# A change to a kernel

A Trainium2 kernel in Tile. Each change is traced through the code before it is run; then its result is given, and at the end why.

## The inputs

From the reference program:

~~~python
D_MODEL = 1024
BATCH = 1
SEQ = 128
DEPTH = 2
DEC_BATCH = 1
DEC_SEQ = 256
PAST_LEN = 128
GRID_W = 64
N_BRANCH = 4
BRANCH_W = 256
RET_HEADS = 4
RET_DK = 64
RET_DV = 64
S5_GROUPS = 16
S5_GROUP_CH = 16
S5_STATE = 64
GLA_HEADS = 4
GLA_DK = 32
GLA_DV = 64
GLA_RANK = 16
GLA_TAU = 16.0
NA_HEADS = 4
NA_DH = 64
NA_WIN_H = 8
NA_WIN_W = 16
D_FF = 4 * D_MODEL
CHUNK = 64
QBLOCK = 128
ROPE_BASE = 10000.0
EPS = 1e-6
IN_SIZES = (RET_HEADS * RET_DK, RET_HEADS * RET_DK, RET_HEADS * RET_DV, RET_HEADS * RET_DV,
            S5_GROUPS * S5_GROUP_CH,
            GLA_HEADS * GLA_DK, GLA_HEADS * GLA_DK, GLA_HEADS * GLA_DV, GLA_HEADS * GLA_DV, 2 * GLA_RANK,
            NA_HEADS * NA_DH, NA_HEADS * NA_DH, NA_HEADS * NA_DH)
D_IN = sum(IN_SIZES)
kernel_name = 'hybrid_diffusion_gated_branch_step'
_first_inputs = setup_inputs
_narrow_inputs = setup_inputs
~~~

The reference program's inputs, by name, type and shape:

~~~text
x_prompt: float32 [1, 128, 1024]
x_sample: float32 [1, 256, 1024]
c: float32 [1, 1024]
cache_na_k: float32 [1, 2, 128, 4, 64]
cache_na_v: float32 [1, 2, 128, 4, 64]
state_ret: float32 [1, 2, 2, 4, 64, 64]
state_s5: float32 [1, 2, 2, 16, 64, 2]
state_gla: float32 [1, 2, 2, 4, 32, 64]
c_ctx: float32 [1024]
w_ada: float32 [2, 1024, 6144]
b_ada: float32 [2, 6144]
g_norm: float32 [2, 4, 1024]
w_in: float32 [2, 1024, 2848]
ret_log_decay: float32 [2, 2, 4]
ret_gn: float32 [2, 256]
s5_lambda_re: float32 [2, 2, 16, 64]
s5_lambda_im: float32 [2, 2, 16, 64]
s5_log_dt: float32 [2, 2, 16]
s5_b_re: float32 [2, 2, 16, 64, 16]
s5_b_im: float32 [2, 2, 16, 64, 16]
s5_c_re: float32 [2, 2, 16, 16, 64]
s5_c_im: float32 [2, 2, 16, 16, 64]
s5_d: float32 [2, 256]
s5_w_glu: float32 [2, 256, 512]
s5_b_glu: float32 [2, 512]
gla_w_gate: float32 [2, 2, 16, 128]
gla_b_gate: float32 [2, 2, 128]
gla_gn: float32 [2, 256]
na_rpb: float32 [2, 4, 15, 31]
w_branch: float32 [2, 4, 256, 1024]
w_merge: float32 [2, 1024, 4096]
b_merge: float32 [2, 4096]
w_out: float32 [2, 1024, 1024]
w_mlp1: float32 [2, 1024, 4096]
w_mlp2: float32 [2, 4096, 1024]
~~~

## The kernel

This version passes the check below. Parts that the changes do not touch are left out, as marked.

~~~python
import math
from contextlib import ExitStack, contextmanager, nullcontext
from itertools import chain
import numpy as np
import concourse.bacc as bacc
import concourse.bass as bass
from concourse import bass_utils, mybir
from concourse.tile import TileContext
F32 = mybir.dt.float32
F32R = mybir.dt.float32r
I32 = mybir.dt.int32
U8 = mybir.dt.uint8
AF = mybir.ActivationFunctionType
ALU = mybir.AluOpType
ADD, SUB, MUL = ALU.add, ALU.subtract, ALU.mult
D = 1024
NCTX = 128
NLAT = 256
T = NCTX + NLAT
DEPTH = 2
KT = D // 128
FF = 4096
EPS = 1e-6
G = 16
NB = T // 8
GRID_W = 64
_OFF = np.cumsum([0, 256, 256, 256, 256, 256, 128, 128, 256, 256, 32, 256, 256, 256])
O_RQ, O_RK, O_RV, O_RG, O_SU, O_GQ, O_GK, O_GV, O_GG, O_GLR, O_NQ, O_NK, O_NV = [int(o) for o in _OFF[:13]]
PR_BG = 300
PR_NORM = 400
RES_POOL = (3, 5, 7)
LOW_POOL = (2, 4)
OUT_ORDER = (0, 2, 1, 3, 5, 4, 6, 7)
OUT_POOL = (2, 5)
NORM_ORDER = "r0 r1 r3 r5 r7 c0 c1 r2 f0 c2 f1 r4 c3 f2 c4 f3 c5 f4 r6 c6 f5 c7 f6 f7".split()
NW = 3
NPRE = 3
NRAW = 2
C_GN, C_BADA, C_BMRG, C_BGLU, C_RGN, C_GGN, C_GB, C_RLC, C_RLB = 0, 32, 80, 112, 116, 118, 120, 122, 126
NCOL = 134
class Kernel:
    def __init__(self, ctx, tc, d):
        self.tc, self.nc, self.d = tc, tc.nc, d
        ent = ctx.enter_context
        self.sb = ent(tc.tile_pool(name="sb", bufs=1))
        self.ps = ent(tc.tile_pool(name="ps", bufs=1, space=bass.MemoryType.PSUM))
        self.n = 0
        self.stream = []
        self.loaded = []
        self.raws = []
        self.after = {}
        self.jobs = []
        self.out = [None] * 4
    def tile(self, tag, shape, dt=F32, bufs=1):
        self.n += 1
        return self.sb.tile(list(shape), dt, tag=tag, name=f"{tag}_{self.n}", bufs=bufs)
    def c1(self, shape=(128, T), dt=F32):
        return self.tile("c1", shape, dt, 5)
    def c3(self, shape, dt=F32):
        return self.tile("c3", shape, dt, 3)
    def g1(self, shape=(128, T), dt=F32):
        return self.tile("g1", shape, dt, 2)
    def g3(self, shape, dt=F32):
        return self.tile("g3", shape, dt, 3)
    def r3(self, shape, dt=F32):
        return self.tile("r3", shape, dt, 2)
    def mid(self, shape, dt=F32):
        return self.tile("mid", shape, dt, 3)
    def sm(self, shape, dt=F32):
        return self.tile("sm", shape, dt, 9)
    def few(self, n, dt=F32):
        return self.tile("few", [128, n], dt, 9)
    def row(self, tag, dt=F32, shape=(128, 8, T)):
        return self.tile(tag, shape, dt, 1)
    def psum(self, tag, shape, bufs):
        self.n += 1
        return self.ps.tile(list(shape), F32, tag=tag, name=f"{tag}_{self.n}", bufs=bufs)
    def mmps(self, n=T, p=128):
        return self.psum("mm", [p, n], 3)
    def xps(self, n=512, p=128):
        return self.psum("mx", [p, n], 3)
    def yps(self, n=512, p=128):
        return self.psum("my", [p, n], 2)
    def split(self, hi, lo, src):
        self.nc.scalar.copy(hi, src)
        self.nc.vector.tensor_tensor(lo, src, hi.bitcast(F32), op=SUB)
    def queue(self, aps):
        self.stream += list(aps)
    def prefetch(self, n):
        nc = self.nc
        while len(self.loaded) < n and (self.stream or self.raws):
            self.load_raw()
            raw = self.raws.pop(0)
            cols = raw.shape[-1]
            wh = self.tile("wh", [128, 1024], F32R, NW)
            wl = self.tile("wl", [128, 1024], F32R, NW)
            self.split(wh[:, :cols], wl[:, :cols], raw)
            self.loaded.append((wh, wl))
            self.load_raw()
    def load_raw(self):
        while self.stream and len(self.raws) < NRAW:
            ap = self.stream.pop(0)
            raw = self.tile("wf", [128, 1024], bufs=NRAW)[:, :ap.shape[-1]]
            self.nc.sync.dma_start(raw, ap)
            self.raws.append(raw)
    def next_w(self, ahead=True):
        self.prefetch(NPRE if ahead else 1)
        self.step()
        return self.loaded.pop(0)
    def start(self, job, rate=1, later=0):
        self.jobs.append([job, rate, later])
        return job
    def piece(self, j):
        traced = self.traced()
        n = len(traced)
        self.tc.cur_priority += j[2]
        more = next(j[0], self) is not self
        self.tc.cur_priority -= j[2]
        for i in traced[n:] if j[2] else ():
            if self.after.get(i.engine):
                self.no_sync(i, self.after[i.engine])
        if not more:
            self.jobs.remove(j)
        return more
    def step(self):
        for j in list(self.jobs):
            for _ in range(j[1]):
                if not self.piece(j):
                    break
    def finish(self, *jobs):
        while any(not jobs or j[0] in jobs for j in self.jobs):
            for j in list(self.jobs):
                if not jobs or j[0] in jobs:
                    self.piece(j)
    def mm3(self, out, lh, ll, rh, rl, start, stop):
        mm = self.nc.tensor.matmul
        mm(out, lh, rh, start=start, stop=False)
        mm(out, lh, rl, start=False, stop=False)
        mm(out, ll, rh, start=False, stop=stop)
    def gemm_a(self, out, xs, start=True, stop=True, m=128, ahead=True):
        wh, wl = self.next_w(ahead)
        for k, (xh, xl) in enumerate(xs):
            self.mm3(out, wh[:, k * m:(k + 1) * m], wl[:, k * m:(k + 1) * m], xh, xl,
                     start and k == 0, stop and k == len(xs) - 1)
    def gemm_first(self, xs):
        ps = [self.mmps() for _ in range(3)]
        w = [self.next_w() for _ in range(3)]
        for k, (xh, xl) in enumerate(xs):
            for p, (wh, wl) in zip(ps, w):
                ws = slice(k * 128, (k + 1) * 128)
                self.mm3(p, wh[:, ws], wl[:, ws], xh, xl, k == 0, k == len(xs) - 1)
        return ps
    def load(self, tag, name, shape, dt=F32, eng=None):
        t = self.tile(tag, shape, dt)
        (eng or self.nc.gpsimd).dma_start(t, self.d[name])
        return t
    def constants(self):
        nc = self.nc
        self.ident = self.load("ident", "c_ident", [128, 128], eng=nc.sync)
        self.ones = self.tile("ones", [128, 128])
        nc.vector.memset(self.ones, 1.0)
        self.negh = self.tile("negh", [128, 12])
        nc.vector.memset(self.negh, -0.5)
    def constants_late(self):
        nc = self.nc
        self.cent = self.load("cent", "c_cent", [128, 128], eng=nc.sync)
        self.perm = self.load("perm", "c_perm", [128, 128], eng=nc.sync)
        self.bones = self.load("bones", "c_bones", [128, 2], eng=nc.sync)
        gm = self.mid([128, 5, 32])
        nc.sync.dma_start(gm, self.d["c_gmask"])
        self.gmask = self.tile("gmask", [128, 5, 32], U8)
        nc.scalar.copy(self.gmask, gm)
    def exp_acc(self, out, x, n):
        v = self.nc.vector
        kf, r, p, ki = self.sm([128, n]), self.sm([128, n]), self.sm([128, n]), self.sm([128, n], I32)
        v.tensor_scalar(kf, x, 1.0 / math.log(2.0), 12582912.0, op0=MUL, op1=ADD)
        v.tensor_scalar(kf, kf, 12582912.0, -126.0, op0=SUB, op1=ALU.max)
        v.tensor_scalar(kf, kf, 127.0, None, op0=ALU.min)
        v.scalar_tensor_tensor(r, kf, -0.693359375, x, op0=MUL, op1=ADD)
        v.scalar_tensor_tensor(r, kf, 2.12194440e-4, r, op0=MUL, op1=ADD)
        cs = [1.0 / math.factorial(i) for i in range(9)]
        v.tensor_scalar(p, r, cs[8], cs[7], op0=MUL, op1=ADD)
        for i in range(6, -1, -1):
            v.tensor_tensor(p, p, r, op=MUL)
            v.tensor_scalar(p, p, cs[i], None, op0=ADD)
        v.tensor_scalar(ki, kf, 127.0, 8388608.0, op0=ADD, op1=MUL)
        v.tensor_tensor(out, p, ki.bitcast(F32), op=MUL)
    def cmul(self, eng, ore, oim, are, aim, bre, bim, shape, tmp, conj=False):
        p, q = tmp(shape), tmp(shape)
        eng.tensor_tensor(ore, are, bre, op=MUL)
        eng.tensor_tensor(p, aim, bim, op=MUL)
        eng.tensor_tensor(oim, are, bim, op=MUL)
        eng.tensor_tensor(q, aim, bre, op=MUL)
        eng.tensor_tensor(ore, ore, p, op=ADD if conj else SUB)
        eng.tensor_tensor(oim, oim, q, op=SUB if conj else ADD)
    def s5_setup(self):
        nc = self.nc
        v = nc.vector
        n = 16 * DEPTH
        sh = [128, n]
        prm = self.s5prm
        lre, lim, ldt = prm[:, 0], prm[:, 1], prm[:, 2]
        self.s5_x0 = prm[:, 3:5]
        dt, xr, xi, e = (self.sm(sh) for _ in range(4))
        self.exp_acc(dt, ldt, n)
        v.tensor_tensor(xr, lre, dt, op=MUL)
        v.tensor_tensor(xi, lim, dt, op=MUL)
        self.exp_acc(e, xr, n)
        q, r, r2, s, co, s2 = (self.sm(sh) for _ in range(6))
        v.tensor_scalar(q, xi, 1.0 / (2 * math.pi), 12582912.0, op0=MUL, op1=ADD)
        v.tensor_scalar(q, q, 12582912.0, None, op0=SUB)
        c1, c2 = 6.28125, 1.93500518798828125e-3
        v.scalar_tensor_tensor(r, q, -c1, xi, op0=MUL, op1=ADD)
        v.scalar_tensor_tensor(r, q, -c2, r, op0=MUL, op1=ADD)
        v.scalar_tensor_tensor(r, q, -(2 * math.pi - c1 - c2), r, op0=MUL, op1=ADD)
        v.tensor_scalar(r, r, 0.25, None, op0=MUL)
        v.tensor_tensor(r2, r, r, op=MUL)
        f = math.factorial
        v.tensor_scalar(s, r2, -1.0 / f(11), 1.0 / f(9), op0=MUL, op1=ADD)
        for k, sg in ((7, -1), (5, 1), (3, -1), (1, 1)):
            v.tensor_tensor(s, s, r2, op=MUL)
            v.tensor_scalar(s, s, sg / f(k), None, op0=ADD)
        v.tensor_tensor(s, s, r, op=MUL)
        v.tensor_scalar(co, r2, 1.0 / f(12), -1.0 / f(10), op0=MUL, op1=ADD)
        for k, sg in ((8, 1), (6, -1), (4, 1), (2, -1), (0, 1)):
            v.tensor_tensor(co, co, r2, op=MUL)
            v.tensor_scalar(co, co, sg / f(k), None, op0=ADD)
        for _ in range(2):
            v.tensor_tensor(s2, s, s, op=MUL)
            v.scalar_tensor_tensor(s, s, 2.0, co, op0=MUL, op1=MUL)
            v.tensor_scalar(co, s2, -2.0, 1.0, op0=MUL, op1=ADD)
        pa = self.c3([128, 2, n, 9])
        v.memset(pa[:, 0, :, 0:1], 1.0)
        v.memset(pa[:, 1, :, 0:1], 0.0)
        v.tensor_tensor(pa[:, 0, :, 1], e, co, op=MUL)
        v.tensor_tensor(pa[:, 1, :, 1], e, s, op=MUL)
        for a, cnt in ((1, 1), (2, 2), (4, 4)):
            sh3 = [128, n, cnt]
            self.cmul(v, pa[:, 0, :, a + 1:a + 1 + cnt], pa[:, 1, :, a + 1:a + 1 + cnt],
                      pa[:, 0, :, 1:1 + cnt], pa[:, 1, :, 1:1 + cnt],
                      pa[:, 0, :, a:a + 1].to_broadcast(sh3), pa[:, 1, :, a:a + 1].to_broadcast(sh3), sh3, self.c1)
        nr, den, d2, a1 = (self.sm(sh) for _ in range(4))
        v.tensor_scalar(nr, pa[:, 0, :, 1], -1.0, None, op0=ADD)
        v.tensor_tensor(den, lre, lre, op=MUL)
        v.tensor_tensor(d2, lim, lim, op=MUL)
        v.tensor_tensor(den, den, d2, op=ADD)
        v.reciprocal(den, den)
        ni = pa[:, 1, :, 1]
        coef = self.tile("s5coef", [128, 2, n])
        v.tensor_tensor(a1, nr, lre, op=MUL)
        v.tensor_tensor(d2, ni, lim, op=MUL)
        v.tensor_tensor(a1, a1, d2, op=ADD)
        v.tensor_tensor(coef[:, 0], a1, den, op=MUL)
        v.tensor_tensor(a1, ni, lre, op=MUL)
        v.tensor_tensor(d2, nr, lim, op=MUL)
        v.tensor_tensor(a1, a1, d2, op=SUB)
        v.tensor_tensor(coef[:, 1], a1, den, op=MUL)
        mu = self.tile("s5mu", [128, 2, 2, n])
        v.tensor_copy(mu[:, 0, 0], pa[:, 0, :, 8])
        v.tensor_copy(mu[:, 0, 1], pa[:, 0, :, 8])
        v.tensor_scalar(mu[:, 1, 0], pa[:, 1, :, 8], -1.0, None, op0=MUL)
        v.tensor_copy(mu[:, 1, 1], pa[:, 1, :, 8])
        pw = self.tile("s5pw", [128, 2, n, 9])
        pv = self.tile("s5pv", [128, 2, n, 8])
        for l in range(DEPTH):
            f0 = slice(l * 16, l * 16 + 8)
            b0 = slice(l * 16 + 8, l * 16 + 16)
            for ri in range(2):
                sg = 1.0 - 2.0 * ri
                nc.scalar.mul(pw[:, ri, f0, :], pa[:, ri, f0, :], sg)
                nc.scalar.mul(pw[:, ri, b0, :], pa[:, ri, b0, ::-1], sg)
                nc.scalar.copy(pv[:, ri, f0, :], pa[:, ri, f0, 7::-1])
                nc.scalar.copy(pv[:, ri, b0, :], pa[:, ri, b0, 0:8])
        self.s5_coef, self.s5_mu, self.s5_pw, self.s5_pv = coef, mu, pw, pv
    def s5_part(self, l, c):
        a, dr = divmod(c, 2)
        o = dr * 8 + 2 * a
        return slice(o, o + 2), slice(l * 16 + o, l * 16 + o + 2)
    def s5_tables(self, l):
        nc, d = self.nc, self.d
        ls = slice(l * 16, l * 16 + 16)
        bc = self.mid([128, 2, 2, 16, 16])
        nc.sync.dma_start(bc, d["s5_bc"][l])
        bb = self.c3([128, 2, 16, 16])
        sh = [128, 16, 16]
        self.cmul(nc.vector, bb[:, 0], bb[:, 1], bc[:, 0, 0], bc[:, 0, 1],
                  self.s5_coef[:, 0, ls].unsqueeze(2).to_broadcast(sh),
                  self.s5_coef[:, 1, ls].unsqueeze(2).to_broadcast(sh), sh, self.c1)
        bbd = self.mid([128, 2, 16, 2, 16])
        nc.gpsimd.memset(bbd, 0.0)
        for par in range(2):
            r = slice(64 * par, 64 * par + 64)
            nc.scalar.copy(bbd[r, :, :, par, :], bb[r])
        return self.s5_write(l, bb), self.s5_readout(l, bc, bbd)
    def s5_write(self, l, bb):
        nc, d = self.nc, self.d
        prev = None
        for c in range(9):
            if c < 8:
                dp, ldp = self.s5_part(l, c)
                sh = [128, 2, 8, 16]
                vv = self.g3([128, 2, 2, 8, 16])
                self.cmul(nc.vector, vv[:, 0], vv[:, 1],
                          bb[:, 0, dp].unsqueeze(2).to_broadcast(sh), bb[:, 1, dp].unsqueeze(2).to_broadcast(sh),
                          self.s5_pv[:, 0, ldp].unsqueeze(3).to_broadcast(sh),
                          self.s5_pv[:, 1, ldp].unsqueeze(3).to_broadcast(sh), sh, self.c1)
            if prev is not None:
                a, dr = divmod(c - 1, 2)
                vt = self.mid([128, 2, 2, 128])
                ps = self.xps()
                for ri in range(2):
                    for j in range(2):
                        o = (2 * ri + j) * 128
                        nc.tensor.transpose(ps[:, o:o + 128], prev[:, ri, j].rearrange("p k h -> p (k h)"), self.ident)
                nc.scalar.copy(vt, ps.rearrange("p (r j n) -> p r j n", r=2, j=2))
                nc.sync.dma_start(d["s5_vt"][l, a, :, :, dr], vt)
            prev = vv
            yield
    def s5_readout(self, l, bc, bbd):
        nc, d = self.nc, self.d
        dg = self.tile("dg", [128, 2, 16])
        nc.sync.dma_start(dg, d["s5_dd"][l])
        strip = self.c3([128, 2, 240])
        prev = None
        for c in range(9):
            if c < 8:
                a, dr = divmod(c, 2)
                dp, ldp = self.s5_part(l, c)
                sh = [128, 2, 9, 16]
                w = (self.g3 if l else self.r3)([128, 2, 2, 9, 16])
                self.cmul(nc.gpsimd, w[:, 0], w[:, 1],
                          bc[:, 1, 0, dp].unsqueeze(2).to_broadcast(sh), bc[:, 1, 1, dp].unsqueeze(2).to_broadcast(sh),
                          self.s5_pw[:, 0, ldp].unsqueeze(3).to_broadcast(sh),
                          self.s5_pw[:, 1, ldp].unsqueeze(3).to_broadcast(sh), sh, self.g1, conj=True)
                nc.sync.dma_start(d["s5_w"][l, a, :, :, dr], w[:, :, :, 1 - dr:9 - dr].rearrange("p r j a h -> p r j (a h)"))
            if prev is not None:
                a, dr = divmod(c - 1, 2)
                half = a // 2
                ps = self.xps()
                for j in range(2):
                    pp = (2 * a + j) % 4
                    o = ps[32 * pp:32 * pp + 32]
                    lo, n = ((0, 128), (16, 128))[dr]
                    for ri in range(2):
                        lh = bbd[:, ri, 8 * dr + 2 * a + j].rearrange("p a h -> p (a h)")
                        nc.tensor.matmul(o[:, 0:128], lh, prev[:, ri, j].rearrange("p a h -> p (a h)")[:, lo:lo + n],
                                         start=ri == 0, stop=ri == 1, tile_position=(0, 32 * pp))
                r = slice(64 * (a % 2), 64 * (a % 2) + 64)
                if dr == 0:
                    nc.scalar.copy(strip[r, half, 112:240], ps[r, 0:128])
                else:
                    nc.scalar.copy(strip[r, half, 0:112], ps[r, 0:112])
                    nc.vector.tensor_tensor(strip[r, half, 112:128], strip[r, half, 112:128], ps[r, 112:128], op=ADD)
                    nc.vector.tensor_tensor(strip[r, half, 112:128], strip[r, half, 112:128], dg[r, half], op=ADD)
            prev = w
            yield
        nc.sync.dma_start(d["s5_strip"][l].rearrange("(a p) n -> p a n", p=128), strip)
    def silu_c(self):
        nc = self.nc
        self.cb = [self.tile("fa", [128, D]), self.tile("fb", [128, 1536])[:, 0:D]]
        for g in range(2):
            cb, th = self.cb[g], self.mid([128, D])
            nc.sync.dma_start(cb, self.d["c2"][g:g + 1, :].to_broadcast([128, D]))
            nc.scalar.activation(th, cb, AF.Tanh, scale=0.5)
            nc.vector.scalar_tensor_tensor(cb, th, 1.0, cb, op0=ADD, op1=MUL)
    def layer_cols(self, l):
        cols = self.tile("cols", [128, NCOL], bufs=2)
        self.nc.sync.dma_start(cols, self.d["cols"][l])
        mod = self.tile("mod", [128, 48, 2], bufs=2)
        return cols, mod
    def ada_col(self, w, mod, n, turn):
        nc = self.nc
        for g in range(2):
            o = mod[:, n, g:g + 1]
            j = self.mid([128, D])
            if (turn + g) % 3 < 2:
                nc.vector.scalar_tensor_tensor(j, w, 0.5, self.cb[g], op0=MUL, op1=MUL, accum_out=o)
            else:
                nc.gpsimd.tensor_tensor(j, w, self.cb[g], op=MUL)
                nc.scalar.activation(j, j, AF.Copy, scale=0.5, accum_out=o)
    def ada(self, l, cm, first, count):
        nc = self.nc
        cols, mod = cm
        for n in range(first, first + count):
            w = self.r3([128, D])
            nc.sync.dma_start(w, self.d["w_ada"][l, n])
            self.ada_col(w, mod, n, 2 * n)
            yield
        fs = slice(first, first + count)
        b = cols[:, C_BADA + first:C_BADA + first + count].unsqueeze(2).to_broadcast([128, count, 2])
        nc.vector.tensor_tensor(mod[:, fs], mod[:, fs], b, op=ADD)
    def ada_start(self, cm):
        nc, d = self.nc, self.d
        cols, mod = cm
        cs = self.tile("fb", [128, 1536])[:, 0:256].rearrange("p (k m) -> p k m", k=8)
        nc.vector.memset(cs, 0.0)
        nc.scalar.activation(cs[:, :, 0:2], self.c2t, AF.Tanh, scale=0.5)
        nc.vector.scalar_tensor_tensor(cs[:, :, 0:2], cs[:, :, 0:2], 1.0, self.c2t, op0=ADD, op1=MUL)
        ps = self.yps()
        rows = [self.row(t, shape=(128, 3072)) for t in ("rA", "rB", "rC", "rD", "hh", "hl")]
        for b in range(0, 32, 2):
            k, j = divmod(b, 4)
            w = rows[b // 6][:, b % 6 * 512:b % 6 * 512 + 1024]
            nc.sync.dma_start(w, d["w_ada0"][k, :, j * 512:(j + 2) * 512])
            for i in range(2):
                r = slice(32 * (j + i), 32 * (j + i) + 32)
                nc.tensor.matmul(ps[r], cs[:, k], w[:, i * 512:(i + 1) * 512],
                                 start=k == 0, stop=k == KT - 1, tile_position=(0, 32 * (j + i)))
        with self.first():
            res = self.tile("fa", [128, D])[:, 0:512]
            nc.scalar.copy(res, ps)
            pt = self.yps()
            for i in range(4):
                nc.tensor.transpose(pt[:, i * 128:(i + 1) * 128], res[:, i * 128:(i + 1) * 128], self.ident)
            b = cols[:, C_BADA:C_BADA + 16].rearrange("p (j i) -> p j i", i=4)
            for g in range(2):
                nc.vector.scalar_tensor_tensor(mod[:, 0:16, g].rearrange("p (j i) -> p j i", i=4),
                                               pt.rearrange("p (i j r) -> p j i r", i=4, j=4)[:, :, :, g], 0.5, b,
                                               op0=MUL, op1=ADD)
    def mod_scale(self, tag, part, gn, plus1, half):
        v = self.nc.vector
        o = self.tile(tag, [128, 8, 2], bufs=2)
        gb = self.cols[:, C_GN + 8 * gn:C_GN + 8 * gn + 8].unsqueeze(2).to_broadcast([128, 8, 2])
        with self.first():
            v.scalar_tensor_tensor(o, self.mod[:, 8 * part:8 * part + 8], 1.0 if plus1 else 0.0, gb, op0=ADD, op1=MUL)
            if half:
                v.tensor_scalar(o, o, 0.5, None, op0=MUL)
        return o
    def colsum(self, ps, sq, first, last):
        for i in range(3):
            self.nc.tensor.matmul(ps[:, i:i + 1], sq[:, i * 128:(i + 1) * 128], self.ones[:, 0:1],
                                  start=first and i == 0, stop=last and i == 2)
    def rstd(self, src):
        r = self.few(3)
        self.nc.gpsimd.tensor_tensor(r, src, self.negh[:, 0:3], op=ALU.pow)
        return r
    def spread(self, r):
        out = self.xps()
        for i in range(3):
            self.nc.tensor.matmul(out[:, i * 128:(i + 1) * 128], r[:, i:i + 1].to_broadcast([128, 128]), self.ident,
                                  start=True, stop=True)
        return out[:, 0:T]
    def first(self):
        return self.tc.high_priority(PR_NORM)
    def no_sync(self, i, before):
        info = mybir.DependencyInfo(mybir.DependencyClass.NoSync, mybir.DependencyReason.DATA)
        self.tc.add_manual_dep(i, before, info, reason="order")
    def traced(self):
        return self.nc.cur_bb.bb.instructions
    @contextmanager
    def in_order(self):
        traced = self.traced()
        n = len(traced)
        yield
        last = {self.nc.vector.engine: None, self.nc.scalar.engine: None, self.nc.gpsimd.engine: None}
        for i in traced[n:]:
            if i.engine in last:
                if last[i.engine]:
                    self.no_sync(i, last[i.engine])
                last[i.engine] = i.name
        self.after = last
    def tally(self, a, k, src, scale, gm, more):
        nc = self.nc
        end = k == KT - 1
        o = 0 if k == 0 else 3
        late = k >= KT - 2
        nc.scalar.activation(a[:, o], src, AF.Square, scale=scale)
        gm()
        if more:
            g = self.m[:, k]
            (nc.vector if late else nc.gpsimd).tensor_tensor(a[:, o + 1], self.x[:, k], g, op=MUL)
            nc.scalar.activation(a[:, o + 2], g, AF.Square)
        n = 3 if more else 1
        if 0 < k < KT - 1:
            for i in range(n):
                (nc.gpsimd if i == 1 and not late else nc.vector).tensor_tensor(a[:, i], a[:, i], a[:, 3 + i], op=ADD)
        if k == KT - 2:
            self.tot = [self.xps()] + ([self.yps(), self.yps()] if more else [])
            with self.first():
                for i in range(n):
                    self.colsum(self.tot[i], a[:, i], True, False)
        if end:
            for i in range(n):
                self.colsum(self.tot[i], a[:, 3 + i], False, True)
    def norm_first(self, x, tmp):
        nc = self.nc
        ps = self.xps()
        for k in range(KT):
            nc.scalar.activation(tmp[:, k], x[:, k], AF.Square)
            if k:
                nc.vector.tensor_tensor(tmp[:, 0], tmp[:, 0], tmp[:, k], op=ADD)
        self.colsum(ps, tmp[:, 0], True, True)
        self.ms = self.tile("ms", [128, 3], bufs=2)
        nc.vector.tensor_scalar(self.ms, ps[:, 0:3], 1.0 / D, None, op0=MUL)
        v = self.few(3)
        nc.vector.tensor_scalar(v, self.ms, EPS, None, op0=ADD)
        return self.spread(self.rstd(v))
    def add_residual(self, k, e):
        e.tensor_tensor(self.m[:, k], self.m[:, k], self.rb1[e is self.nc.vector], op=MUL)
        e.tensor_tensor(self.x[:, k], self.x[:, k], self.m[:, k], op=ADD)
    def residual(self, more=True):
        nc = self.nc
        v = nc.vector
        v1 = self.few(3)
        v.tensor_scalar(v1, self.tot[0][:, 0:3], 1.0 / D, EPS, op0=MUL, op1=ADD)
        r1 = self.rstd(v1)
        rb = self.spread(r1)
        self.rb1 = [self.c1(), rb]
        self.prefetch(NPRE)
        nc.scalar.copy(self.rb1[0], rb)
        if not more:
            return None
        q, ms, v2 = self.few(3), self.tile("ms", [128, 3], bufs=2), self.few(3)
        v.tensor_tensor(q, self.tot[2][:, 0:3], r1, op=MUL)
        v.scalar_tensor_tensor(q, self.tot[1][:, 0:3], 2.0, q, op0=MUL, op1=ADD)
        v.tensor_tensor(q, q, r1, op=MUL)
        v.scalar_tensor_tensor(ms, q, 1.0 / D, self.ms, op0=MUL, op1=ADD)
        v.tensor_scalar(v2, ms, 0.0, EPS, op0=ALU.max, op1=ADD)
        self.ms = ms
        return self.spread(self.rstd(v2))
    def apply_norm(self, rb, scale, shift, more=True):
        nc = self.nc
        V, P, A = nc.vector, nc.gpsimd, nc.scalar
        u = self.m
        hh, hl = self.row("hh", F32R), self.row("hl", F32R)
        def c(k):
            V.tensor_tensor(u[:, k], self.x[:, k], rb, op=MUL)
            for g, cs in ((0, slice(0, NCTX)), (1, slice(NCTX, T))):
                if k:
                    A.activation(u[:, k, cs], u[:, k, cs], AF.Identity, bias=shift[:, k, g:g + 1],
                                 scale=scale[:, k, g:g + 1])
                else:
                    V.tensor_scalar(u[:, k, cs], u[:, k, cs], scale[:, k, g:g + 1], shift[:, k, g:g + 1],
                                    op0=MUL, op1=ADD)
            (A.copy if k else V.tensor_copy)(hh[:, k], u[:, k])
        def f(k):
            (P if k in LOW_POOL else V).tensor_tensor(hl[:, k], u[:, k], hh[:, k].bitcast(F32), op=SUB)
        def r(k):
            if more:
                self.add_residual(k, P if k in RES_POOL else V)
        for j in NORM_ORDER:
            {"r": r, "c": c, "f": f}[j[0]](int(j[1]))
        return [(hh[:, k], hl[:, k]) for k in range(KT)]
    def gate_silu(self, o, hs):
        nc = self.nc
        for i in range(2):
            ps = self.mmps()
            self.gemm_a(ps, hs)
            th = self.c1()
            nc.scalar.activation(th, ps, AF.Tanh, scale=0.5)
            nc.vector.scalar_tensor_tensor(o[:, i], th, 1.0, ps, op0=ADD, op1=MUL)
    def gemm_v(self, o, hs):
        nc = self.nc
        ps = [self.mmps(256) for _ in range(3)]
        for half in range(2):
            wh, wl = self.next_w()
            for i in range(3):
                cs = slice(i * 128, (i + 1) * 128)
                for kk in range(4):
                    k = half * 4 + kk
                    hh, hl = hs[k]
                    ws = slice(kk * 256, (kk + 1) * 256)
                    self.mm3(ps[i], hh[:, cs], hl[:, cs], wh[:, ws], wl[:, ws], k == 0, k == 7)
        for i in range(3):
            nc.scalar.copy(o[:, i], ps[i])
    def put_branches(self):
        self.brh, self.brl = self.row("rE", F32R), self.row("rX", F32R)
        for br in (1, 3, 0, 2):
            for i in range(2):
                self.split(self.brh[:, 2 * br + i], self.brl[:, 2 * br + i], self.out[br][:, i])
    def head_norm(self, o, gate, gn):
        nc = self.nc
        vps = self.xps()
        for i in range(2):
            ps = self.xps()
            nc.tensor.matmul(ps[:, 0:T], self.cent, o[:, i], start=True, stop=True)
            sq = self.c1()
            nc.scalar.activation(sq, ps[:, 0:T], AF.Square)
            nc.vector.tensor_copy(o[:, i], ps[:, 0:T])
            for j in range(3):
                nc.tensor.matmul(vps[:, i * 6 + 2 * j:i * 6 + 2 * j + 2], sq[:, j * 128:(j + 1) * 128], self.bones,
                                 start=True, stop=True)
        r = self.few(12)
        nc.vector.tensor_scalar(r, vps[:, 0:12], EPS, None, op0=ADD)
        nc.gpsimd.tensor_tensor(r, r, self.negh, op=ALU.pow)
        for i in range(2):
            ps = self.xps()
            for j in range(3):
                for par in range(2):
                    c = i * 6 + 2 * j + par
                    nc.tensor.matmul(ps[64 * par:64 * par + 64, j * 128:(j + 1) * 128], r[:, c:c + 1].to_broadcast([128, 64]),
                                     self.ident, start=True, stop=True)
            nc.vector.tensor_tensor(o[:, i], o[:, i], ps[:, 0:T], op=MUL)
            nc.vector.scalar_tensor_tensor(o[:, i], o[:, i], gn[:, i:i + 1], gate[:, i], op0=MUL, op1=MUL)
    def s5_in(self, l, hs):
        nc, d = self.nc, self.d
        first = self.gemm_first(hs)
        for half in range(2):
            ps = first[half]
            su = self.c1([128, 8, NB])
            nc.scalar.copy(su.rearrange("p k c -> p c k"), ps.rearrange("p (c k) -> p c k", k=8))
            nc.sync.dma_start(d["s5_u"][l, half * 128:(half + 1) * 128], su.rearrange("p k c -> p (k c)"))
        self.u8 = self.tile("u8", [128, G, NB])
        src = d["s5_u"][l].rearrange("(g h) (k c) -> k h g c", h=16, k=8)
        for k in range(8):
            nc.sync.dma_start(self.u8[16 * k:16 * k + 16], src[k])
        return first[2]
    def s5_read(self, l):
        nc, d, g = self.nc, self.d, self.nc.gpsimd
        vx = self.row("rC", shape=(128, 2, 2, 16, NB))
        vs, xs = vx[:, 0], vx[:, 1]
        for a in range(4):
            vt = self.mid([128, 2, 2, 2, 128])
            nc.sync.dma_start(vt, d["s5_vt"][l, a])
            ps = self.xps()
            pv = ps[:, 0:8 * NB].rearrange("p (j d r c) -> p j d r c", j=2, d=2, r=2)
            for j in range(2):
                for dr in range(2):
                    for ri in range(2):
                        for par in range(2):
                            r = slice(64 * par, 64 * par + 64)
                            nc.tensor.matmul(pv[r, j, dr, ri], vt[:, ri, dr, j, r], self.u8[:, 4 * a + 2 * j + par],
                                             start=True, stop=True)
            for ri in range(2):
                f0, b0 = slice(2 * a, 2 * a + 2), slice(8 + 2 * a, 10 + 2 * a)
                nc.scalar.copy(vs[:, ri, f0], pv[:, :, 0, ri])
                nc.scalar.copy(vs[:, ri, b0, 0:16], pv[:, :, 1, ri, 15::-1])
                nc.scalar.copy(vs[:, ri, b0, 16:48], pv[:, :, 1, ri, 47:15:-1])
            yield
        self.s5_vx = vx
    def s5_scan(self, l):
# ... lines 632 to 666 left out
    def s5_out(self, l):
# ... lines 668 to 671 left out
        for pp in range(2):
            mk = self.mid([128, 8, 128])
            for k in range(8):
                nc.sync.dma_start(mk[16 * k:16 * k + 16], ksrc[:, 8 * pp:8 * pp + 8, (7 - k) * 16:(7 - k) * 16 + 128])
            ps = self.yps()
            for aa in range(2):
                w = self.mid([128, 2, 2, 2, 128])
                nc.sync.dma_start(w, d["s5_w"][l, 2 * pp + aa])
                for j in range(2):
# ... lines 681 to 704 left out
        for a in range(2):
            nc.scalar.mul(ge[:, a].rearrange("p (c k) -> p k c", k=8), u[:, a].rearrange("p (k c) -> p k c", k=8), 0.5)
        wg = self.mid([128, 2, 512])
        nc.sync.dma_start(wg, d["w_glu"][l])
        for i in range(2):
# ... lines 710 to 736 left out
        ps = self.mmps()
        self.gemm_a(ps, hs)
        nc.scalar.mul(self.gq, ps, 32 ** -0.5)
        ps = self.mmps()
        self.gemm_a(ps, hs)
        nc.scalar.copy(self.gk, ps)
        ps = self.mmps(T, 32)
        self.gemm_a(ps, hs, m=32)
# ... lines 745 to 756 left out
        rs = self.g3([128, 774])
# ... lines 758 to 763 left out
    def gla_mix(self, l):
        nc = self.nc
        V, P, A = nc.vector, nc.gpsimd, nc.scalar
# ... lines 767 to 773 left out
        def grams(ps, kx, i, w, flip):
            for b in range(128 // w):
                o = i * 128 + w * (b ^ flip)
                nc.tensor.matmul(ps[w * b:w * b + w], kx[:, i * 128 + w * b:i * 128 + w * b + w], qbd[:, :, o:o + w],
                                 start=True, stop=True, tile_position=(0, w * b))
# ... lines 779 to 797 left out
        ps = self.xps()
# ... lines 799 to 844 left out
        tot = self.tile("tot", [128, 2])
# ... lines 846 to 912 left out
    def ret_mix(self, l):
        nc = self.nc
        V, A = nc.vector, nc.scalar
        v, q, k = self.rv, self.rq, self.rk
        rs = self.tile("rs", [128, 768])
# ... lines 918 to 978 left out
    def na_in(self, l, hs, nq0):
        nc = self.nc
        self.ft = self.row("rE", shape=(128, 3072))
        self.nk = self.tile("fa", [128, 2, 512])
        fb = self.tile("fb", [128, 1536])
# ... lines 984 to 987 left out
        ps = self.mmps()
# ... lines 989 to 997 left out
    def na_mix(self, l):
        nc = self.nc
        V, A = nc.vector, nc.scalar
# ... lines 1001 to 1040 left out
    def gates(self, tag, j, hs):
        nc = self.nc
        gt = self.row(tag)
        for e in range(2):
            for n in range(4):
                ps = self.mmps()
                self.gemm_a(ps, hs)
                c = n * 8 + 2 * j + e
                nc.scalar.activation(gt[:, e * 4 + n], ps, AF.Tanh, scale=0.5, bias=self.bmrg_h[:, c:c + 1])
        return gt
# ... lines 1051 to 1066 left out
    def gains(self, k, src, gain):
        for g, cs in ((0, slice(0, NCTX)), (1, slice(NCTX, T))):
            self.nc.scalar.activation(self.m[:, k, cs], src[:, cs], AF.Copy, scale=gain[:, k, g:g + 1])
# ... lines 1070 to 1108 left out
        g1 = self.mod_scale("mg1", 2, 1, False, True)
# ... lines 1110 to 1121 left out
    def mlp_up(self, half, hs):
# ... lines 1123 to 1126 left out
        for i in range(16):
            if first:
                ps = first.pop(0)
            else:
                ps = self.mmps()
                self.gemm_a(ps, hs)
            rl, sq = self.c1(), self.c1()
            nc.scalar.activation(rl, ps, AF.Relu)
            nc.scalar.activation(sq, rl, AF.Square)
            self.split(hh[i][0], hh[i][1], sq)
        return hh
    def mlp_down(self, half, hh, norm):
# ... lines 1139 to 1169 left out
    def norm(self, l, part):
        self.cols, self.mod = self.cm[l]
        return (self.mod_scale(f"ma{part}", part + 1, 2 * part // 3, True, False), self.mod[:, 8 * part:8 * part + 8])
# ... lines 1173 to 1193 left out
    def _half(self, tag, c, n):
        o = self.tile(tag, [128, n], bufs=2)
        self.nc.vector.tensor_scalar(o, self.cols[:, c:c + n], 0.5, None, op0=MUL)
        return o
    def weights(self, l):
        d = self.d
        out = list(d["w_in"][l, i] for i in range(22))
        out = out[0:2] + out[8:14] + out[2:4] + [d["w_glr"][l]] + out[4:8] + out[14:]
        mrg = [d["w_merge"][l, i] for i in range(32)]
        br = [d["w_branch"][l, i] for i in range(8)]
        out += mrg[0:16] + br[0:2] + mrg[16:24] + br[2:4] + mrg[24:32] + br[4:8]
        out += [d["w_out"][l, i] for i in range(8)]
        for half in range(2):
            out += [d["w_mlp1"][l, half * 16 + i] for i in range(16)]
            out += [d["w_mlp2"][l, half, k, s] for k in range(8) for s in range(2)]
        return out
# ... lines 1210 to 1244 left out
def body(tc, d):
    with ExitStack() as ctx:
        dram = ctx.enter_context(tc.tile_pool(name="dram", bufs=1, space=bass.MemoryType.DRAM))
        for k, s in SCRATCH.items():
            d[k] = dram.tile(list(s), F32, tag=k, name=k)
        Kernel(ctx, tc, d).run()
def _blocks(w):
    k, n = w.shape
    return np.ascontiguousarray(w.reshape(k // 128, 128, n // 128, 128).transpose(2, 1, 0, 3)).reshape(n // 128, 128, k)
# ... lines 1254 to 1283 left out
def _bias_index():
    t = np.arange(NLAT)
    r, c = t // GRID_W, t % GRID_W
    cs = np.clip(c - 8, 0, GRID_W - 16)
    ok = (c[None] >= cs[:, None]) & (c[None] < cs[:, None] + 16)
    ri = r[None] - r[:, None] + 7
    ci = np.clip(c[None] - c[:, None] + 15, 0, 30)
    return np.where(ok, ri * 31 + ci, 15 * 31)
def layout(i):
# ... lines 1293 to 1299 left out
    L = DEPTH
    def colz(v):
        return v.reshape(-1, 128).T
# ... lines 1303 to 1317 left out
    def tok(w):
        return w.reshape(2, 4, 128, 256).transpose(0, 2, 1, 3).reshape(2, 128, 1024)
    def wi(l, o, n):
        return i["w_in"][l][:, o:o + n]
# ... lines 1322 to 1343 left out
    def st(v):
        return v.reshape(L, 2, 8, 2, 64).transpose(3, 4, 0, 1, 2).reshape(128, L * 16)
# ... lines 1346 to 1376 left out
OUTS = {
# ... lines 1378 to 1380 left out
SCRATCH = {
# ... lines 1382 to 1384 left out
def unlayout(r):
    y = r["o_x"].reshape(D, T).T
    nk = r["o_nk"].transpose(0, 3, 2, 1).reshape(DEPTH, NCTX, 4, 64)
    nv = r["o_nv"].reshape(DEPTH, NCTX, 4, 64)
    ret = r["o_ret"].reshape(DEPTH, 2, 64, 2, 2, 64).transpose(0, 4, 3, 1, 2, 5).reshape(DEPTH, 2, 4, 64, 64)
    s5 = r["o_s5"].reshape(DEPTH, 2, 64, 2, 2, 8).transpose(0, 4, 5, 1, 2, 3).reshape(DEPTH, 2, 16, 64, 2)
    gl = r["o_gla"].reshape(DEPTH, 2, 4, 32, 4, 64)
    gl = np.stack([gl[:, :, h, :, h] for h in range(4)], 2)
    c = np.ascontiguousarray
    return (c(y[None, :NCTX]), c(y[None, NCTX:]), c(nk[None]), c(nv[None]), c(ret[None]), c(s5[None]), c(gl[None]))
def kernel(**inputs):
# ... lines 1396 to 1398 left out
    for k, v in a.items():
        d[k] = nc.dram_tensor(k, list(v.shape), mybir.dt.from_np(v.dtype), kind="ExternalInput").ap()
    for k, s in OUTS.items():
        d[k] = nc.dram_tensor(k, list(s), F32, kind="ExternalOutput").ap()
# ... lines 1403 to 1409 left out
~~~

## The check

Each version is built for the chip and then run in the instruction-level simulator with its race detector on. The run must end, and the outputs must be finite and agree with the reference within bounds. A version can fail by a data race, a semaphore race, a deadlock, NaN or inf, wrong values, a read of memory that it has not written, or a refusal by the build. The simulator fills memory that was never written with NaN and refuses most reads of bytes that still belong to an earlier tile. Tile gives a tile its slot at its first write; tiles of one tag take their slots in the order in which the code first writes them, while other ready work may be reordered; a deadlock over slots is found when the kernel is built.

## Change 1, to the kernel above

~~~diff
--- before.py
+++ after.py
@@ -35,7 +35,7 @@
 NORM_ORDER = "r0 r1 r3 r5 r7 c0 c1 r2 f0 c2 f1 r4 c3 f2 c4 f3 c5 f4 r6 c6 f5 c7 f6 f7".split()
 NW = 3
 NPRE = 3
-NRAW = 2
+NRAW = 3
 C_GN, C_BADA, C_BMRG, C_BGLU, C_RGN, C_GGN, C_GB, C_RLC, C_RLB = 0, 32, 80, 112, 116, 118, 120, 122, 126
 NCOL = 134
 class Kernel:
@@ -65,7 +65,7 @@
     def r3(self, shape, dt=F32):
         return self.tile("r3", shape, dt, 2)
     def mid(self, shape, dt=F32):
-        return self.tile("mid", shape, dt, 3)
+        return self.tile("mid", shape, dt, 2)
     def sm(self, shape, dt=F32):
         return self.tile("sm", shape, dt, 9)
     def few(self, n, dt=F32):
@@ -157,7 +157,7 @@
     def constants(self):
         nc = self.nc
         self.ident = self.load("ident", "c_ident", [128, 128], eng=nc.sync)
-        self.ones = self.tile("ones", [128, 128])
+        self.ones = self.tile("ones", [128, 1])
         nc.vector.memset(self.ones, 1.0)
         self.negh = self.tile("negh", [128, 12])
         nc.vector.memset(self.negh, -0.5)
@@ -428,7 +428,7 @@
         return o
     def colsum(self, ps, sq, first, last):
         for i in range(3):
-            self.nc.tensor.matmul(ps[:, i:i + 1], sq[:, i * 128:(i + 1) * 128], self.ones[:, 0:1],
+            self.nc.tensor.matmul(ps[:, i:i + 1], sq[:, i * 128:(i + 1) * 128], self.ones,
                                   start=first and i == 0, stop=last and i == 2)
     def rstd(self, src):
         r = self.few(3)
~~~

### Trace

1. The hunks in order.
   - `NRAW = 2` to `3`: tag "wf" in `load_raw` gets 3 slots, and the list `self.raws` may hold 3.
   - `mid`: tag "mid" goes from 3 slots to 2.
   - `ones`: shape [128, 128] to [128, 1].
   - `colsum`: the moving operand `self.ones[:, 0:1]` becomes `self.ones`.

2. Does the deeper raw queue overrun its slots? `raw = self.tile("wf", [128, 1024], bufs=NRAW)` uses the same constant as `len(self.raws) < NRAW`. First `prefetch`: `load_raw` loads A, B, C into 3 slots; A is popped and `self.split` reads it twice; A is then appended to `loaded` as wh/wl. The second `load_raw` creates D, whose DMA waits for A's two readers, both already emitted. A middle trip repeats this with B and E. At the end `self.stream` is empty, the loop runs on `or self.raws`, and three raws drain. Nothing that A's release needs comes after D, so this closes.

3. Is `ones` still written before use and legal? `nc.vector.memset(self.ones, 1.0)` covers all 128×1 elements. The matmul takes lhsT [128, 128], rhs [128, 1] and out `ps[:, i:i + 1]`, the same shapes as before, in fp32. The only printed reader is `colsum`. `na_mix`, `gla_mix`, `ret_mix` and others are partly left out; a wider use there cannot be seen and is not assumed.

4. Space, in bytes per partition: "wf" gains 1024 × 4 = 4096. "mid" loses one slot, which is at least 4096 since [128, 2, 2, 16, 16] is 1024 floats. "ones" loses up to 508. No growth results.

5. How many "mid" tiles must be live together? The simple users:
   - `constants_late` holds one `gm` until its copy.
   - `silu_c` holds one `th` per turn.
   - `ada_col` holds one `j` per turn.
   - `s5_read` holds one `vt` per a.
   - In `s5_out` the printed lines show `mk` and then `w` inside `for aa`. If `mk` serves both trips that makes two live, and the second `w` follows the first one's matmuls. Two slots suffice for what is printed; `wg` follows later.

6. `s5_tables` is different. `bc = self.mid([128, 2, 2, 16, 16])` is filled by DMA, then `bbd = self.mid([128, 2, 16, 2, 16])` by memset. Both are passed on by `return self.s5_write(l, bb), self.s5_readout(l, bc, bbd)`. In the readout, `bc[:, 1, 0, dp]` is read at c = 0 to 7 and `lh = bbd[:, ri, ...]` at c = 1 to 8. So both slots are taken until almost the end of the readout. Meanwhile the write generator creates `vt = self.mid([128, 2, 2, 128])` at c = 1 to 8. That is a third tile: formerly slot 3, now none.

7. Can the readout simply run ahead, so that `bc` is released and `vt` goes on? Take one piece of each generator per turn, write first. Tag "mx" has 3 PSUM slots and both generators use `self.xps()`.
   - Turn c = 1: W1 takes an mx slot; its transposes finish, but `nc.scalar.copy(vt, ps...)` waits for a mid slot, so W1 stays held. R1 takes a slot, is copied to `strip`, and is freed.
   - Turn c = 2: W2 takes a slot and its `vt` waits behind the first. R2 passes through the last slot and frees it.
   - Turn c = 3: W3 takes the last slot. R3 has none.

8. With R3 blocked, `prev` (the w of c = 2) is not released. For l = 0 w lives in "r3" with 2 slots: c = 2 and c = 3 fill them, so the c = 4 `cmul` on gpsimd cannot write, and the reads of `bc` at c = 4 to 7 never happen. For l = 1 "g3" has 3 slots shared with `vv`, which is no freer. `bbd` also needs the matmuls of c = 3 to 8. The cycle is: `vt` needs `bc` or `bbd` released, these need the readout, the readout needs an mx slot, the mx slots need the `vt` copies.

9. Does the order of the generators matter? If the whole write is chained first, W1, W2 and W3 fill mx before R1, and the cycle is the same. A readout emitted wholly, or nearly so, before the write escapes. The callers in `run` and `layer` are left out. However, both generators yield per c, and `step` (at the default `rate=1`) and `finish` rotate over `self.jobs` one piece each, which fits interleaving.

10. Could another "mid" user make things easier? No: a `j` from `ada_col` queued between them also waits, and for l = 0 its `w` occupies an "r3" slot that the readout needs. That adds a second road to the same cycle.

11. Weighing: the raw queue, `ones` and space hold on the printed lines. The removed third mid slot is what `vt` lived in beside `bc` and `bbd`; a slot deadlock found by the build is the likely first failure. The remaining doubt is the unseen order in which the two generators are driven.

Verdict before the run: it deadlocks (chance of passing: 14 in 100).

### Result

The version deadlocked.

~~~text
DeadlockException: Deadlock detected!
Tile rs_1762_9573 (needed by I-9574, InstDMACopy from kernel.py::920) is waiting for a slot of tag 'rs' of pool 'sb' (bufs=1); all of that tag's slots are held by rs_455_2435.
Tile mid_68_374 (needed by I-375, InstDMACopy from kernel.py::170) is waiting for a slot of tag 'mid' of pool 'sb' (bufs=2); all of that tag's slots are held by mid_50_285, mid_54_296.
Tile dg_908_4873 (needed by I-4874, InstDMACopy from kernel.py::322) is waiting for a slot of tag 'dg' of pool 'sb' (bufs=1); all of that tag's slots are held by dg_95_466.
Tile fb_604_3341 (needed by I-3347, InstDMACopy from kernel.py::363) is waiting for a slot of tag 'fb' of pool 'sb' (bufs=1); all of that tag's slots are held by fb_129_648.
Tile r3_152_740 (needed by I-743, InstTensorTensor from kernel.py::190) is waiting for a slot of tag 'r3' of pool 'sb' (bufs=2); all of that tag's slots are held by r3_120_541, r3_139_675.
Tile g1_166_808 (needed by I-811, InstTensorTensor from kernel.py::191) is waiting for a slot of tag 'g1' of pool 'sb' (bufs=2); all of that tag's slots are held by g1_153_741, g1_154_742.
Tile mx_142_685 (needed by I-686, InstMatmult from kernel.py::346) is waiting for a slot of tag 'mx' of pool 'ps' (bufs=3); all of that tag's slots are held by mx_107_495, mx_119_534, mx_138_668.
Tile g3_175_857 (needed by I-860, InstTensorTensor from kernel.py::190) is waiting for a slot of tag 'g3' of pool 'sb' (bufs=3); all of that tag's slots are held by g3_134_658, g3_147_723, g3_160_790.
Tile rE_601_3322 (needed by I-3328, InstTensorCopy from kernel.py::85) is waiting for a slot of tag 'rE' of pool 'sb' (bufs=1); all of that tag's slots are held by rE_127_646.
Tile fa_1483_7971 (needed by I-7973, InstDMACopy from kernel.py::986) is waiting for a slot of tag 'fa' of pool 'sb' (bufs=1); all of that tag's slots are held by fa_603_3340.
[cut]
~~~

## Trying a fix

Steps 6 to 8 found it: mid_50 and mid_54 fit `bc` and `bbd` by tile numbering. mid_68 is `gm`, queued before every `vt`; mx_107, mx_119 and mx_138 are the write's, mx_142 the readout's. Short-lived tiles need slots outside "mid", including `j` beside layer 1's tables.

~~~diff
--- before.py
+++ after.py
@@ -167,5 +167,5 @@
         self.perm = self.load("perm", "c_perm", [128, 128], eng=nc.sync)
         self.bones = self.load("bones", "c_bones", [128, 2], eng=nc.sync)
-        gm = self.mid([128, 5, 32])
+        gm = self.c3([128, 5, 32])
         nc.sync.dma_start(gm, self.d["c_gmask"])
         self.gmask = self.tile("gmask", [128, 5, 32], U8)
@@ -307,5 +307,5 @@
             if prev is not None:
                 a, dr = divmod(c - 1, 2)
-                vt = self.mid([128, 2, 2, 128])
+                vt = self.c3([128, 2, 2, 128])
                 ps = self.xps()
                 for ri in range(2):
@@ -373,5 +373,5 @@
         for g in range(2):
             o = mod[:, n, g:g + 1]
-            j = self.mid([128, D])
+            j = self.r3([128, D])
             if (turn + g) % 3 < 2:
                 nc.vector.scalar_tensor_tensor(j, w, 0.5, self.cb[g], op0=MUL, op1=MUL, accum_out=o)
~~~

Once `pa` is released, "c3" holds `bb` and `strip` and leaves one slot of at least 2304 bytes for `gm` (640) and each `vt` (2048), so the mx slots drain. "r3" holds `w` and one `j`. No slot is added or enlarged. The risk is left-out users of "c3" or "r3" that need the same slots together, or a left-out "mid" user during the readout; this looks less likely than success. Chance of passing: 70 in 100.

The patched version passed the check.

The run confirms that the ring opens once short tiles leave "mid"; the patched version was not run on a chip. The patch cures the fault and keeps every line of the change. "r3" gives up holding two `w` at once for `ada`. "Need" is too strong: a third "mid" slot would also open the ring, its space beside three "wf" slots untested. The `j` hunk guesses at left-out callers; no hunk was tested alone.

## Why change 1 failed

One rule behind the ring comes from the check's text: tiles of one tag are first written in the order in which the code writes them. A tile that waits for its slot therefore holds back all later tiles of its tag, even where its own work has nothing to do with theirs. `gm` is only the head of that queue: without it each `vt` would still find both "mid" slots taken by `bc` and `bbd`. In "mx" the same rule puts the write's tiles of c = 1 to 3 before the readout's tile of c = 3, so the readout cannot pass them. Before the change the third "mid" slot protected these lines: `gm`, then each `vt`, passed through it while `bc` and `bbd` kept the other two.

On a chip. The build stops while the instructions are being ordered, so no program exists and nothing reaches a chip.

The trace in hindsight. The verdict was right, and steps 6 to 8 decided it.

One detail of step 8 is false: not all reads of `bc` from c = 4 on are lost. The holders g1_153_741 and g1_154_742 are the two `cmul` temporaries of c = 4, so their products, which read `bc[:, 1, 1, dp]`, were already placed. The products that write w at c = 4 and those of later c were still missing, so `bc` stays held and the verdict stands. Step 5 is incomplete: "holds one `gm` until its copy" is true, but that `gm` is itself the first refused tile, ahead of every `vt` named in step 6.

Step 9 relied on left-out callers; the tile numbers (mx_138 followed by r3_139, then mx_142) settle the alternation of write and readout. Step 10's second road through `ada_col` was a conditional guess, and the message shows no `ada` tile in "r3". Steps 2 and 3 are borne out by the patched version, which passes with `NRAW = 3` and `ones` at [128, 1].

To carry over. When a shared tag loses a slot, list its tiles that stay in use for long, such as those handed to generators. Where they take every slot that is left, ask whether any later tile of that tag, a short setup tile included, must be written before one of them can be released.
